# A change to a kernel

A Trainium2 kernel in Tile. Each change is traced through the code before it is run; then its result is given, and at the end why.

## The inputs

From the reference program:

~~~python
D_MODEL = 1024
BATCH = 1
SEQ = 1024
DEPTH = 1
DEC_BATCH = 1
DEC_SEQ = 32
PAST_LEN = 256
CHUNK = 64
HEAD_DIM = 64
H_MLSTM = 4
H_FOX = 8
G_GMLP = 4
D_MLSTM = H_MLSTM * HEAD_DIM
D_FOX = H_FOX * HEAD_DIM
D_GMLP = G_GMLP * HEAD_DIM
D_MIX = D_MLSTM + D_FOX + D_GMLP
MLP_CHUNK = 128
Q_BLOCK = 128
D_FF = ((8 * D_MODEL + 3 * 256 - 1) // (3 * 256)) * 256
IN_SIZES = (D_MLSTM, D_MLSTM, D_MLSTM, D_MLSTM, H_MLSTM, H_MLSTM, D_FOX, D_FOX, D_FOX, H_FOX, D_GMLP, D_GMLP)
N_IN = 4 * D_MLSTM + 2 * H_MLSTM + 3 * D_FOX + H_FOX + 2 * D_GMLP
ALPHA = (2 * DEPTH) ** 0.25
BETA = (8 * DEPTH) ** -0.25
LN_EPS = 1e-5
HN_EPS = 1e-6
FOX_SCALE = HEAD_DIM ** -0.5
kernel_name = "hybrid_mlstm_fox_gmlp_stream_step"
_drawn_inputs = setup_inputs
def setup_inputs(seed: int = 0) -> dict:
    key = jax.random.key(seed)
    ks = jax.random.split(key, 40)
    cnt = [0]
    def nk():
        cnt[0] += 1
        return ks[cnt[0] - 1]
    def nrm(shape, s=1.0):
        return s * jax.random.normal(nk(), shape, jnp.float32)
    def uni(shape, lo, hi):
        return jax.random.uniform(nk(), shape, jnp.float32, lo, hi)
    return {
        'x_prompt': nrm((BATCH, SEQ, D_MODEL)),
        'x_sample': nrm((DEC_BATCH, DEC_SEQ, D_MODEL)),
        'cache_fox_k': nrm((DEPTH, DEC_BATCH, PAST_LEN, H_FOX, HEAD_DIM)),
        'cache_fox_v': nrm((DEPTH, DEC_BATCH, PAST_LEN, H_FOX, HEAD_DIM)),
        'cache_fox_logf': jax.nn.log_sigmoid(3.5 + nrm((DEPTH, DEC_BATCH, PAST_LEN, H_FOX))),
        'state_mlstm_C': nrm((DEPTH, DEC_BATCH, H_MLSTM, HEAD_DIM, HEAD_DIM), 0.5),
        'state_mlstm_n': nrm((DEPTH, DEC_BATCH, H_MLSTM, HEAD_DIM), 0.5),
        'state_mlstm_m': nrm((DEPTH, DEC_BATCH, H_MLSTM)),
        'c_prompt': nrm((BATCH, D_MODEL)),
        'c_sample': nrm((DEC_BATCH, D_MODEL)),
        'w_ada': nrm((DEPTH, D_MODEL, 6 * D_MODEL), 0.5 * D_MODEL ** -0.5),
        'b_ada': nrm((DEPTH, 6 * D_MODEL), 0.05),
        'w_in': nrm((DEPTH, D_MODEL, N_IN), D_MODEL ** -0.5),
        'b_mlstm_i': nrm((DEPTH, H_MLSTM), 0.1),
        'b_mlstm_f': uni((DEPTH, H_MLSTM), 3.0, 6.0),
        'mlstm_norm_g': 1.0 + nrm((DEPTH, D_MLSTM), 0.05),
        'b_fox_f': uni((DEPTH, H_FOX), 2.0, 5.0),
        'gmlp_ln_g': 1.0 + nrm((DEPTH, D_GMLP), 0.05),
        'gmlp_ln_b': nrm((DEPTH, D_GMLP), 0.05),
        'gmlp_ws': nrm((DEPTH, G_GMLP, MLP_CHUNK, MLP_CHUNK), MLP_CHUNK ** -0.5),
        'gmlp_bs': 1.0 + nrm((DEPTH, G_GMLP, MLP_CHUNK), 0.1),
        'w_o': nrm((DEPTH, D_MIX, D_MODEL), BETA * D_MIX ** -0.5),
        'ln1_g': 1.0 + nrm((DEPTH, D_MODEL), 0.05),
        'ln1_b': nrm((DEPTH, D_MODEL), 0.05),
        'w_gate': nrm((DEPTH, D_MODEL, D_FF), D_MODEL ** -0.5),
        'w_up': nrm((DEPTH, D_MODEL, D_FF), D_MODEL ** -0.5),
        'w_down': nrm((DEPTH, D_FF, D_MODEL), BETA * D_FF ** -0.5),
        'ln2_g': 1.0 + nrm((DEPTH, D_MODEL), 0.05),
        'ln2_b': nrm((DEPTH, D_MODEL), 0.05),
    }
def setup_inputs(seed=0):
    import zlib
    import numpy as np
    out = dict(_drawn_inputs(seed))
    spreads = {}
    factors = {'cache_fox_logf': 31.829, 'mlstm_norm_g': 8.0, 'gmlp_bs': 3.118}
    for name, (base, spread) in spreads.items():
        noise = np.random.default_rng([zlib.crc32(name.encode()), seed]).standard_normal(out[name].shape)
        drawn = base * np.exp(spread * noise) if base else spread * noise
        out[name] = __import__('jax').numpy.asarray(drawn.astype(out[name].dtype))
    for name, factor in factors.items():
        out[name] = (out[name] * factor).astype(out[name].dtype)
    return out
~~~

## The kernel

This version passes the check below. Parts that the changes do not touch are left out, as marked.

~~~python
from contextlib import ExitStack
# ... lines 2 to 8 stand in the diff
ALU = mybir.AluOpType
AX = mybir.AxisListType
PSUM = bass.MemoryType.PSUM
DRAM = bass.MemoryType.DRAM
P = 128
# ... lines 14 to 16 left out
T = 1056
NS = 32
# ... lines 19 to 31 left out
HPA = 200
HPU = 3000
MLB = (1, 3, 5, 6, 7)
RESE = "pp"
ORDER = "q0 f0 q1 a f1 a q2 f2 k0 k1p s a q3 f3 a v q4 f4 a q5 f5 o a m0 q6 f6 a m1 q7 m2 f7 a m3"
# ... lines 37 to 48 stand in the diff
ALPHA = 2.0 ** 0.25
LN_EPS = 1e-5
HN_EPS = 1e-6
NEG = -1e30
def weave(*parts):
    parts = list(parts)
    while parts:
        for p in list(parts):
            if next(p, parts) is parts:
                parts.remove(p)
def f(ap):
    return ap.bitcast(F32)
class Kernel:
    def __init__(self, ctx, tc, d):
        self.ctx, self.tc, self.nc, self.d = ctx, tc, tc.nc, d
        self.n = 0
        self.adabufs = 2
        self.phase = "start"
    def pool(self, name, bufs=1, ctx=None, **kw):
        if "space" not in kw:
            kw["reuse_waits"] = "tile"
        return (ctx or self.ctx).enter_context(self.tc.tile_pool(name=name, bufs=bufs, **kw))
    def t(self, pool, shape, dt=F32, tag=None, bufs=None):
        self.n += 1
        kw = {} if bufs is None else {"bufs": bufs}
        return pool.tile(shape, dt, tag=tag, name=f"{self.phase}_{tag}_{self.n}", **kw)
    def load(self, out, in_):
        self.lastload = self.nc.sync.dma_start(out, in_)
        return self.lastload
    def store(self, out, in_):
        self.nc.sync.dma_start(out, in_)
    def weights(self, src, nk, ncol, eng=None, loaded=None):
# ... lines 81 to 83 left out
        for k0 in range(0, nk, step):
            w = step * ncol
            if loaded:
                raw = loaded[k0 // step]
            else:
                raw = self.t(self.wp, [P, 1056], F32, "raw", RAW)
                self.lastraw = self.load(raw[:, :w], src[:, k0 * ncol:k0 * ncol + w])
            hi = self.t(self.wp, [P, 1056], F32R, "whi", WB)
            lo = self.t(self.wp, [P, 1056], F32R, "wlo", WB)
            nc.scalar.copy(hi[:, :w], raw[:, :w])
            (eng or nc.vector).tensor_tensor(lo[:, :w], raw[:, :w], f(hi[:, :w]), ALU.subtract)
# ... lines 95 to 97 left out
    def gemm(self, ps, w, cols, xh, xl, start=True, stop=True, more=False):
        nc = self.nc
        n = len(w)
        for k in range(n):
            hi, lo = w[k][0][:, cols], w[k][1][:, cols]
# ... lines 103 to 105 left out
    def constants(self):
        nc, d = self.nc, self.d
        c = self.cst = self.pool("cst")
        t = lambda shape, tag, dt=F32: self.t(c, shape, dt, tag)
        self.colp = t([P, 92], "colp")
        self.ct = t([P, KT, 2], "ct")
        self.load(self.ct, d["cT"])
        self.ones32 = t([P, 32], "ones32")
# ... lines 114 to 131 stand in the diff
        nc.vector.memset(self.onesm, 1.0 / D)
# ... lines 133 to 141 stand in the diff
        e = t([P, KT, 2], "ce")
        nc.scalar.activation(e, self.ct, AF.Exp, scale=-1.0)
        nc.vector.tensor_scalar(e, e, 1.0, None, ALU.add)
# ... lines 145 to 167 stand in the diff
        pt = ps[:, 256:512]
        for half in range(2):
            nc.tensor.transpose(pt[:, half * P:(half + 1) * P], a[:, half * P:(half + 1) * P], self.ident)
        m = self.t(self.pada, [P, 4], F32, "adam", 2)
        nc.vector.tensor_reduce(m.rearrange("p (h j) -> p h j", h=2), pt.rearrange(
            "p (h g j) -> p h j g", h=2, g=4)[:, :, 0:2, :], AX.X, ALU.add)
        self.ada_end(u, m)
# ... lines 175 to 193 left out
    def h1(self, k, x):
# ... lines 195 to 199 left out
        for g in range(2):
# ... lines 201 to 203 left out
            nc.vector.tensor_tensor(lo[:, k, :], src, f(hi[:, k, :]), ALU.subtract)
        nc.scalar.copy(self.hs[:, k, 0:NS], h[:, S:])
        nc.vector.tensor_tensor(self.hs[:, k, NS:], h[:, S:], f(self.h1t[1][0][:, k, 512:]), ALU.subtract)
# ... lines 207 to 212 left out
    def fm_unit(self, src, evac, groups=(0, 1), eng=None):
        self.phase = "fm"
        w = self.weights(src, KT, P, eng)
        for o, n in self.ranges(groups):
            ps = self.t(self.pg, [P, 512], F32, "g")
            self.gemm(ps[:, :n], w, slice(0, P), *self.h1parts(o, n))
            evac(o, n, ps[:, :n])
    def fm_first(self, src):
        self.phase = "fm"
        parts = [(m, o, n) for o, n in ((0, 512), (512, 272), (784, 272)) for m in range(2)]
        banks = [self.t(p, [P, 512], F32, x) for p, x in
                 ((self.pg, "g"), (self.pg, "g"), (self.pg, "g"), (self.pss, "s"), (self.pss, "s"), (self.po, "o"))]
        a, x, raw = {}, {}, []
        def load(k):
            a[k] = self.ada_load(k, self.p0, "araw", AB)
            x[k] = self.h1_load(k)
        def load_w():
            i = len(raw)
            raw.append(self.t(self.wp, [P, 1056], F32, "raw", RAW))
            self.load(raw[i][:, :1024], src[:, 1024 * i:1024 * i + 1024])
# ... lines 233 to 235 left out
        self.ada(0, self.p0, "araw", AB, self.pt, "t", a[0])
        w = []
        for k in range(KT):
            if k < KT - 1:
# ... lines 240 to 242 left out
                self.ada(k + 1, self.p0, "araw", AB, self.pt, "t", a[k + 1])
            self.h1(k, x[k])
            self.phase = "fm"
            if k % 4 == 0:
                i = k // 4
                w += self.weights(src[:, 1024 * i:1024 * i + 1024], 4, 256, None, [raw[i]])
# ... lines 249 to 253 left out
        for (m, o, n), ps in zip(parts, banks):
# ... lines 255 to 258 left out
        for m in range(2):
            self.store(self.dmqk[:, m], out[m])
    def tm_unit(self, src, ncol, evac, tiles=range(9), eng=None):
        nc = self.nc
        self.phase = "tm"
        w = self.weights(src, KT, ncol, eng)
        for tt in tiles:
            ps = self.t(self.pg, [P, 512], F32, "g")
            for k in range(KT):
# ... lines 268 to 273 left out
                else:
                    if k:
                        nc.tensor.matmul(ps[:32, :ncol], self.hs[:, k, 0:NS], lo, start=False, stop=False)
                    nc.tensor.matmul(ps[:64, :ncol], self.hs[:, k, :], hi, start=k == 0, stop=k == 7)
                    if k == 0:
                        nc.tensor.matmul(ps[:32, :ncol], self.hs[:, k, 0:NS], lo, start=False, stop=False)
            if tt < 8:
                evac(tt, ps, P)
            else:
                tmp = self.t(self.sm, [NS, 264], F32, "tmsum", 1)
# ... lines 284 to 286 left out
                evac(tt, r, NS) if evac != self.evac_gmlp else evac(tt, r, NS, ps)
    def evac_v(self, half):
        nc = self.nc
        def evac(tt, ps, n):
# ... lines 291 to 298 stand in the diff
            self.store(self.d["o_v"][tt * P:(tt + 1) * P, cols], raw)
            hl = self.t(self.sm, [P, 4, 2, 64], F32R, "vhl", 2)
            src = ps[:, :256].rearrange("p (h e) -> p h e", h=4)
            nc.vector.tensor_copy(hl[:, :, 0, :], src)
            nc.vector.tensor_tensor(hl[:, :, 1, :], src, f(hl[:, :, 0, :]), ALU.subtract)
            self.store(self.dv[:, tt, 512 * half:512 * half + 512],
                       f(hl).rearrange("p h two e -> p (h two e)"))
        return evac
    def evac_raw(self, dst):
        nc = self.nc
        def evac(tt, ps, n):
            if tt < 8:
                raw = self.t(self.sm, [P, 256], F32, "traw", 2)
                nc.scalar.copy(raw, ps[:, :256])
                self.store(dst[:, tt, :], raw)
            else:
                self.store(dst[:n, tt, :], ps[:n, :256])
        return evac
    def rstd(self, out, var, eps, sp, tag, bufs=1):
# ... lines 318 to 320 left out
        v = self.t(sp, list(out.shape), F32, tag, bufs)
# ... lines 322 to 324 left out
    def evac_gv(self, tt, ps, n):
# ... lines 326 to 331 left out
        self.rstd(r[:n], mv[:n, 1:2], self.eps5[:n], self.sm, "brt")
        v = self.t(self.sm, [P, 256], F32, "traw", 2)
        nc.vector.tensor_scalar(v[:n], ps[:n, :256], mv[:n, 0:1], r[:n], ALU.subtract, ALU.mult)
        nc.gpsimd.tensor_tensor(v[:n], v[:n], self.rowg[:n, 0:256], ALU.mult)
        nc.gpsimd.tensor_tensor(v[:n], v[:n], self.rowg[:n, 256:512], ALU.add)
        self.store(self.dvn[:n, tt, :], v[:n])
        if tt == 8:
            self.store(self.d["o_vn"], v[:n])
    def evac_qk(self, h):
        nc = self.nc
        def evac(o, n, ps):
            hi = self.t(self.sm, [P, 272], F32R, "qkh", 3)
            lo = self.t(self.sm, [P, 272], F32R, "qkl", 2)
            kr = self.t(self.sm, [P, 272], F32, "qkr", 3)
            nc.scalar.activation(hi[:, :n], ps, AF.Copy, scale=self.qsc)
            nc.vector.scalar_tensor_tensor(lo[:, :n], ps, self.qsc, f(hi[:, :n]), ALU.mult, ALU.subtract)
            nc.gpsimd.tensor_tensor(kr[:, :n], f(hi[:, :n]), f(lo[:, :n]), ALU.add)
            self.store(self.dqh[h, :, o:o + n], f(hi[:, :n]))
# ... lines 350 to 356 stand in the diff
        def evac(o, n, ps):
            r = self.t(self.sm, [P, 272], F32, "qkr", 3)
            nc.scalar.activation(r[:, :n], ps, AF.Copy, scale=scale)
            self.store(self.dmqk[:, i, o:o + n], r[:, :n])
        return evac
    def gates(self):
        self.phase = "gates"
        nc, d = self.nc, self.d
        ctx = ExitStack()
        gp = self.pool("gates", ctx=ctx)
# ... lines 367 to 385 left out
        self.store(d["o_lf"].rearrange("(j p) h -> p j h", p=P), ls[:, 0:8, 4:12])
        self.store(d["o_lfs"], ls[:NS, 8, 4:12])
# ... lines 388 to 396 left out
        for j0 in (0, 4, 8):
            nj = min(4, 9 - j0)
            ps = self.t(self.pt, [P, 512], F32, "t")
            for j in range(nj):
                o = ps[:96, j * P:(j + 1) * P]
                nc.tensor.matmul(o, gs[:, j0 + j, :], self.tri, start=True, stop=False)
                nc.tensor.matmul(o, gl[:, j0 + j, :], self.ident, start=False, stop=True)
# ... lines 404 to 408 left out
        for j in range(8):
# ... lines 410 to 413 left out
            nc.vector.tensor_tensor(fr[64:72, 5, :], ft[64:72], f(fr[64:72, 4, :]), ALU.subtract)
            nc.vector.tensor_scalar(fr[64:72, 0:2, :], f(fr[64:72, 4:6, :]), -1.0, None, ALU.mult)
            nc.gpsimd.memset(f(fr[64:72, 2:4, :]), 1.0)
            self.store(self.dfs[:, :, j * P:(j + 1) * P], f(fr[64:72]))
        nc.vector.tensor_copy(self.sf[64:72, :], rb[64:72, 8, 0:NS])
# ... lines 419 to 443 left out
        nc.vector.tensor_copy(me[:, 8:9], M[:, 8, NS - 1:NS])
        self.store(d["o_m"], m0[:, 8:9])
        mes = t([4, 1], "mes")
        nc.vector.tensor_tensor(mes, me[:, 8:9], b[:, 8, NS - 1:NS], ALU.add)
        self.store(d["o_ms"], mes)
# ... lines 449 to 452 left out
        nc.vector.tensor_tensor(d0, m0x, me, ALU.subtract)
        self.store(self.dd0, d0)
        self.store(self.dM, M)
# ... lines 456 to 458 left out
        nc.vector.tensor_tensor(rs[32:36, 1:], m0x[:, 1:].unsqueeze(2).to_broadcast([4, 8, P]), M[:, 1:], ALU.subtract)
        nc.vector.scalar_tensor_tensor(rs[64:68], M, -1.0, b, ALU.mult, ALU.subtract)
        nc.vector.tensor_tensor(rs[96:100], rb[0:4], me.unsqueeze(2).to_broadcast([4, 9, P]), ALU.subtract)
        for j0 in (0, 4, 8):
            nj = min(4, 9 - j0)
            ps = self.t(self.pt, [P, 512], F32, "t")
            for j in range(nj):
                nc.tensor.transpose(ps[:, j * P:(j + 1) * P], rs[:, j0 + j, :], self.ident)
# ... lines 467 to 469 left out
        ctx.close()
# ... lines 471 to 485 left out
    def mlstm(self, j):
        self.phase = "mlstm"
# ... lines 488 to 512 left out
        self.phase = "mlstm"
        lean = self.nextm > 4
        w = mb if lean else t([P, 4, P], "mw")
        for h in range(4):
            nc.vector.scalar_tensor_tensor(w[:L, h, :L], mb[:L, h, :L], col[:L, 0, h:h + 1],
                                           self.maskbig[:L, :L], ALU.subtract, ALU.max)
# ... lines 519 to 525 left out
        self.phase = "mlstm"
        kt = self.t(self.pt, [P, 512], F32, "t")
        for i in range(2):
            nc.tensor.transpose(kt[:L, i * P:(i + 1) * P], qk[:, 2 + i, :L], self.ident)
        kw = t([P, 4, 64], "mkw")
        nc.vector.tensor_tensor(kw[:L], kt[:L, :256].rearrange("p (h e) -> p h e", h=4),
                                col[:L, 3, :].unsqueeze(2).to_broadcast([L, 4, 64]), ALU.mult)
        yield
        self.phase = "mlstm"
# ... lines 535 to 539 left out
        if j:
# ... lines 541 to 543 left out
            nc.vector.tensor_tensor(tot[:L], qi[:L, :260].rearrange("p (h e) -> p h e", h=4),
                                    col[:L, 1, :].unsqueeze(2).to_broadcast([L, 4, 65]), ALU.mult)
# ... lines 546 to 549 left out
        self.phase = "mlstm"
# ... lines 551 to 562 left out
        if j >= 7:
            oc, on = ("o_C", "o_n") if j == 7 else ("o_Cs", "o_ns")
            for a in range(2):
                r = slice(64 * a, 64 * a + 64)
                self.store(self.d[oc][r], C[r, :, 65 * a:65 * a + 64])
                self.store(self.d[on][r].unsqueeze(2), C[r, :, 65 * a + 64:65 * a + 65])
        yield
        self.phase = "mlstm"
# ... lines 571 to 574 left out
        bc = lambda x: x[:L].unsqueeze(2).to_broadcast([L, 4, 64])
# ... lines 576 to 581 left out
        nc.vector.tensor_tensor(hm[:L], hm[:L], bc(mu), ALU.subtract)
# ... lines 583 to 588 left out
        self.rstd(rs[:L], var[:L], self.eps6[:L], mx, "mrt")
# ... lines 590 to 592 left out
        self.phase = "mlstm"
        self.to_mix(hm.rearrange("p h e -> p (h e)"), j, L, 0, mx)
    def to_mix(self, x, j, L, k0, pool, bank=None):
        nc = self.nc
        ps = bank or self.t(self.pt, [P, 512], F32, "t")
        for i in range(2):
            nc.tensor.transpose(ps[:, i * P:i * P + L], x[:L, i * P:(i + 1) * P], self.ident[:L, :L])
# ... lines 600 to 603 left out
        self.store(self.dmix[c][:, k0:k0 + 2, o:o + L], s[:, :, :L])
    def evac_gmlp(self, tt, ps, n, bank=None):
# ... lines 606 to 620 left out
    def fox(self, h, chunks):
        self.phase = "fox"
# ... lines 623 to 626 left out
        b = self.foxbufs
        k1 = t([P, nk], F32R, "k1", b[0])
        qp = t([P, nq], F32R, "qp", b[1])
        k2 = t([68, nk], F32R, "k2", b[2])
# ... lines 631 to 639 left out
        self.load(f(k2[0:64]), self.dql[h, 64:128, :nk])
        self.load(f(k2[64:68]), self.dfs[h, 0:4, :nk])
        self.load(f(v), self.dv[:, :nb, h * P:(h + 1) * P])
        for tiles in chunks:
            o = tiles[0] * P - q0
            n = len(tiles) * P
            yield from self.fox_chunk(h, tiles, nk, n, k1, k2, qp[:, o:o + n], q2[:, o:o + n], v)
    def mixer_pool(self, name, ctx, bufs, **kw):
        self.mx = self.pool(name, ctx=ctx, **kw)
# ... lines 649 to 655 stand in the diff
        t = lambda shape, dt, tag, bufs: self.t(mx, shape, dt, tag, bufs)
        probs = []
        for i in tiles:
            n = (i + 1) * P
# ... lines 660 to 663 left out
            sums = self.t(mx, [P, 2], F32, "fsm", 3)
            pr = t([P, W], F32, "p", b[4])
            banks = []
            for x, (lo, hi) in enumerate(cuts):
# ... lines 668 to 670 left out
                nc.tensor.matmul(s[:, :w], q2[:, qc], k2[:, lo:hi], start=False, stop=True)
                if hi == n:
                    nc.vector.tensor_tensor_reduce(s[:, :w], s[:, :w], self.maskw[:, 512 - w:], -1.0,
                                                   mxs[:, 0:1] if x else -NEG, ALU.add, ALU.min, mxs[:, x:x + 1])
# ... lines 675 to 678 left out
            for x, (lo, hi) in enumerate(cuts):
                nc.scalar.activation(pr[:, lo:hi], banks[x][:, :hi - lo], AF.Exp, bias=m,
                                     scale=-1.0 if hi == n else 1.0, accum_out=sums[:, x:x + 1])
            if len(cuts) > 1:
                nc.vector.tensor_tensor(sums[:, 0:1], sums[:, 0:1], sums[:, 1:2], ALU.add)
            nc.vector.reciprocal(sums[:, 0:1], sums[:, 0:1])
            if FP[tiles[0] // 4]:
                nc.scalar.activation(pr[:, :n], pr[:, :n], AF.Copy, scale=sums[:, 0:1])
            else:
                nc.vector.tensor_scalar(pr[:, :n], pr[:, :n], sums[:, 0:1], None, ALU.mult)
            probs.append(pr)
            yield
            self.phase = "fox"
# ... lines 692 to 694 left out
        order = [0] + list(range(full, nb)) + list(range(1, full))
        step = 512 // nq
        held = None
        for x in range(0, nb, step):
            ps = self.t(self.pt, [P, 512], F32, "t")
            ph = t([P, 512], F32R, "pth", nph)
            pl = t([P, 512], F32R, "ptl", 2)
            at, blocks = 0, []
            for b in order[x:x + step]:
                first = max(0, b - tiles[0])
                for y in range(first, len(tiles)):
                    nc.tensor.transpose(ps[:, at + (y - first) * P:at + (y - first + 1) * P],
                                        probs[y][:, b * P:(b + 1) * P], self.ident)
                blocks.append((b, first * P, slice(at, at + nq - first * P)))
                at += nq - first * P
            nc.scalar.copy(ph[:, :at], ps[:, :at])
            nc.vector.tensor_tensor(pl[:, :at], ps[:, :at], f(ph[:, :at]), ALU.subtract)
            for b, lo, r in blocks:
# ... lines 713 to 719 left out
            self.phase = "fox"
        if held is not None:
            nc.tensor.matmul(o[:, :nq], v[:, 0, :], held[:, :nq], start=False, stop=True)
        tmp = t([64, nq], F32, "fo", 1)
# ... lines 724 to 727 left out
        o = tiles[0] * P - GO[c]
        self.store(self.dmix[c][64 * (h % 2):64 * (h % 2) + 64, 2 + h // 2, o:o + nq], r[:, :nq])
    def fox_sample(self):
        self.phase = "foxs"
# ... lines 732 to 738 stand in the diff
        nc.vector.tensor_copy(lp[:, :, 64:72], lf)
        ps = self.t(self.pt, [P, 512], F32, "t")
        for j in range(2):
            nc.tensor.matmul(ps[:96, j * P:(j + 1) * P], lp[:, j, :], self.tri, start=True, stop=True)
        fr = t([72, 2, N], "p", self.foxbufs[4])
# ... lines 744 to 746 left out
        nc.vector.tensor_scalar(F[:, PAST:], self.sf[64:72, :], F[:, PAST - 1:PAST], None, ALU.add)
        nc.vector.tensor_scalar(fr[64:72, 1, :], F, -1.0, None, ALU.mult)
        self.store(self.dsf, fr[64:72])
        q = t([66, 8, NS], "q2", self.foxbufs[1])
# ... lines 751 to 758 stand in the diff
        self.load(vc, d["cache_v"])
        for g in range(2):
            hs = slice(4 * g, 4 * g + 4)
            kc = t([66, 4, PAST], "k1", self.foxbufs[0])
# ... lines 763 to 766 left out
            for x in range(4):
                r = slice(32 * x, 32 * x + 32)
                nc.tensor.matmul(s[r, :PAST], q[:, 4 * g + x, :], kc[:, x, :], start=True, stop=True)
                nc.tensor.matmul(s[r, PAST:N], q[:, 4 * g + x, :], kn[:, 4 * g + x, :], start=True, stop=True)
            nc.vector.tensor_tensor(s[:, PAST:N], s[:, PAST:N], self.smask, ALU.add)
# ... lines 772 to 774 left out
            pr = t([P, N], "p", self.foxbufs[4])
# ... lines 776 to 778 left out
            ps = self.t(self.pt, [P, 512], F32, "t")
            for b in range(3):
                w = P if b < 2 else NS
                nc.tensor.transpose(ps[:w, b * P:(b + 1) * P], pr[:, b * P:b * P + w], self.ident)
            pT = t([P, 3, P], "pth", self.foxbufs[5])
            nc.scalar.copy(pT[:, 0:2, :].rearrange("p b q -> p (b q)"), ps[:, 0:256])
            nc.scalar.copy(pT[0:NS, 2, :], ps[0:NS, 256:384])
            o = self.t(self.po, [P, 512], F32, "o")
            for x in range(4):
                h = 4 * g + x
                r = slice(64 * (x % 2), 64 * (x % 2) + 64)
# ... lines 790 to 796 stand in the diff
            self.store(self.dmix[1][:, 2 + 2 * g:4 + 2 * g, 512:544], res)
    def ln_begin(self, eng, pivot=True, early=False):
        st = {"eng": eng, "pivot": pivot, "sum": False, "order": range(KT)}
        if early:
# ... lines 801 to 808 left out
    def ln_pivot(self, st, z, sl, pool=None, tag="t"):
        nc = self.nc
        ps = self.t(pool or self.pt, [P, 512], F32, tag)
# ... lines 812 to 814 left out
        nc.vector.tensor_tensor(z[:, 0, sl], z[:, 0, sl], st["pv"][:, sl], ALU.subtract)
# ... lines 816 to 829 left out
    def ln_stats(self, st, sl):
        nc = self.nc
        n = sl.stop - sl.start
        pm = self.t(self.pt, [P, 512], F32, "t")[:, :n]
        more = st.get("more", [])
        for i, x in enumerate([st["zs"][:, sl]] + [x for x, _ in more]):
            nc.tensor.matmul(pm, self.onesm, x, start=i == 0, stop=i == len(more))
        pq = self.t(self.pt, [P, 512], F32, "t")[:, :n]
        for i, x in enumerate([st["qs"][:, sl]] + [x for _, x in more]):
            nc.tensor.matmul(pq, self.onesm, x, start=i == 0, stop=i == len(more))
# ... lines 840 to 842 left out
        nc.vector.scalar_tensor_tensor(v, pq, self.epsa, v, ALU.add, ALU.subtract)
# ... lines 844 to 858 left out
    def wo_mix(self, c, ks, cuts=None):
        self.phase = f"wo{c}"
        nc = self.nc
        for a, b in cuts or MM[c]:
            for k in ks:
# ... lines 864 to 866 left out
                nc.vector.tensor_tensor(self.hl[c][a][:, k], r, f(self.hh[c][a][:, k]), ALU.subtract)
# ... lines 868 to 871 left out
    def wo(self, c, st, cuts, eng, res=None):
        self.phase = f"wo{c}"
# ... lines 874 to 878 left out
        for m in range(KT):
# ... lines 880 to 883 left out
            ps = [self.t(self.pg, [P, 512], F32, "g") for _ in cuts]
# ... lines 885 to 893 left out
    def sublayer_end(self, c, z, m, ps, gate, st, a, b):
        sl = slice(a, b)
        pivot = st and st["pivot"]
        if pivot and m:
            self.nc.gpsimd.tensor_tensor(z[:, m, sl], z[:, m, sl], st["pv"][:, sl], ALU.subtract)
# ... lines 899 to 906 left out
    def ln1(self, c, st, a, b):
        self.phase = f"lna{c}"
        nc, z, hh, hl, sl = self.nc, self.z[c], self.hh[c][a], self.hl[c][a], slice(a, b)
        r, e = self.ln_stats(st, sl)
        for k in range(KT):
            yield
            self.phase = f"lna{c}"
            zk = z[:, k, sl]
            nc.vector.tensor_tensor(zk, zk, e, ALU.subtract)
# ... lines 916 to 920 left out
            if c:
                self.store(self.dh[:, k, sl], h)
            nc.scalar.copy(hh[:, k], h)
            nc.vector.tensor_tensor(hl[:, k], h, f(hh[:, k]), ALU.subtract)
    def ln1_res(self, c):
        self.phase = f"lna{c}"
# ... lines 927 to 945 left out
    def up(self, c, j, act, pool, cuts, w=None):
        self.phase = f"up{c}"
# ... lines 948 to 950 left out
        for a, b in cuts:
            ps = []
            for i in range(2):
                p = self.t((self.pg, self.pu)[i], [P, 512], F32, self.utag[i])[:, :b - a]
# ... lines 955 to 957 left out
                if i == 0:
                    yield
                    self.phase = f"up{c}"
# ... lines 961 to 966 left out
            nc.vector.tensor_tensor(s, ps[0], s, ALU.mult)
            nc.vector.tensor_tensor(s, ps[1], s, ALU.mult)
            nc.scalar.copy(ah[:, a:b], s)
            self.lastal = nc.vector.tensor_tensor(al[:, a:b], s, f(ah[:, a:b]), ALU.subtract)
# ... lines 971 to 984 stand in the diff
        whole = [self.t(self.ph, [P, 4352], F32R, x, 1) for x in ("ah", "al")]
        self.T = [[x[:, i:i + 2176].rearrange("p (k n) -> p k n", k=4) for x in whole] for i in (0, 2176)]
        a, b = slice(0, 272), slice(272, 544)
        def rows(k):
            x, y = ((self.t(self.px, [P, 544], F32, "c", 2) for _ in range(2)) if k % 2 else
                    (f(self.t(self.px, [P, 544], F32R, z, 1)) for z in ("w2h", "w2l")))
# ... lines 991 to 995 left out
        for k in range(4):
            self.phase = "sup"
            x, y = ahead[k]
            with self.tc.issue_after(self.lastal.ins):
                tt(y[:, b], y[:, b], x[:, b], ALU.subtract)
                tt(x[:, b], x[:, a], x[:, b], ALU.subtract)
                stt(x[:, a], x[:, a], -1.0, y[:, b], ALU.mult, ALU.subtract)
                stt(y[:, a], x[:, a], -1.0, y[:, a], ALU.mult, ALU.subtract)
            for z, (h, l) in zip((x, y), self.T):
                nc.scalar.copy(h[:, k], z)
                tt(l[:, k], z, f(h[:, k]), ALU.subtract)
# ... lines 1007 to 1009 left out
    def corner_store(self):
        for i, x in enumerate(self.whole):
            self.store(self.dx[:, i], f(x[:, 0:4, 256:512]))
    def corner_load(self):
        for i, x in enumerate(self.whole):
            self.load(f(x[:, 0:4, 256:512]), self.dx[:, i])
    def sup_operand0(self):
        nc = self.nc
        tt, stt = nc.vector.tensor_tensor, nc.vector.scalar_tensor_tensor
        self.T0 = ([self.t(self.pT, [P, 4, 512], F32R, x, 1) for x in ("th", "tl")],
                   [self.t(self.pT, [P, 4, 256], F32R, x, 1) for x in ("uh", "ul")])
        a, b = slice(0, 256), slice(256, 512)
        ys = [f(self.t(self.px, [P, 512], F32R, "w2h", 1)), f(self.t(self.px, [P, 512], F32R, "w2l", 1)),
              self.t(self.px, [P, 512], F32, "c", 1), self.t(self.px, [P, 512], F32, "raw2", 1)]
        (th, tl), (uh, ul) = self.T0
        for k in range(4):
            self.phase = "sup"
            x, y = self.t(self.p2, [P, 544], F32, "sil", SIL)[:, :512], ys[k]
            for q, o in ((k, x), (k + 4, y)):
                nc.scalar.activation(o, self.z[0][:, q], AF.Identity, bias=self.modcol("sh2", q)[0],
                                     scale=self.modcol("sc2", q)[0])
            tt(y[:, b], y[:, b], x[:, b], ALU.subtract)
            tt(x[:, b], x[:, a], x[:, b], ALU.subtract)
            stt(x[:, a], x[:, a], -1.0, y[:, b], ALU.mult, ALU.subtract)
            stt(y[:, a], x[:, a], -1.0, y[:, a], ALU.mult, ALU.subtract)
            nc.scalar.copy(th[:, k], x)
            tt(tl[:, k], x, f(th[:, k]), ALU.subtract)
            nc.scalar.copy(uh[:, k], y[:, b])
            tt(ul[:, k], y[:, b], f(uh[:, k]), ALU.subtract)
            yield
        yield
        self.phase = "sup"
        h, l = self.whole
        for k in range(4):
            nc.scalar.copy(h[:, k, b], ys[k][:, a])
            tt(l[:, k, b], ys[k][:, a], f(h[:, k, b]), ALU.subtract)
        yield
    def sup(self, c, j, act, pool):
        self.phase = f"sup{c}"
# ... lines 1049 to 1053 left out
        raw = [self.t(self.wp, [P, 1056], F32, "raw", RAW)[:, :1024] for _ in range(2)]
        raw.append(self.t(self.px, [P, 512], F32, "raw2", 1))
        self.load(raw[0], self.d["w_gu"][j][:, :1024])
        self.load(raw[1], self.dp[j].rearrange("p b n -> p (b n)"))
        self.lastraw = self.load(raw[2], self.d["w_gu"][j][:, 1536:])
        lo, hi = slice(0, 512), slice(512, 1024)
        def split(h, l, x):
            nc.scalar.copy(h, x)
            tt(l, x, f(h), ALU.subtract)
            return [(h[:, k * P:k * P + P], l[:, k * P:k * P + P]) for k in range(x.shape[1] // P)]
        big = lambda x: split(*(self.t(self.wp, [P, 1056], F32R, y, WB)[:, :1024] for y in ("whi", "wlo")), x)
        w1 = big(raw[0])
        add = (nc.vector if c else nc.gpsimd).tensor_tensor
        add(raw[0][:, lo], raw[0][:, lo], raw[1][:, hi], ALU.add)
        add(raw[0][:, hi], raw[0][:, hi], raw[0][:, lo], ALU.add)
        w3 = big(raw[0])
        w4 = big(raw[1])
        w2 = split(*(self.t(self.px, [P, 512], F32R, x, 1) for x in ("w2h", "w2l")), raw[2])
# ... lines 1072 to 1079 left out
        def bank():
            self.nbank += 1
            i = self.nbank % 2
            return self.t((self.pg, self.pu)[i], [P, 512], F32, self.utag[i])[:, :n]
        prod = lambda ps, w, x, start=True: self.gemm(ps, w, slice(0, P), *x, start, True, not start)
        small = lambda: self.t(self.p2, [P, 272], F32, "tmp", 4)[:, :n]
        part = lambda: self.t(self.px, [P, 272], F32, "u", 2) if c else small()
        ct = self.t(self.px, [P, 2 * n], F32, "c", 1 + c)
# ... lines 1088 to 1099 left out
        self.phase = f"sup{c}"
# ... lines 1101 to 1118 left out
        self.lastal = tt(al, ct, f(ah), ALU.subtract)
        yield
        self.phase = f"sup{c}"
    def last_weights(self, dst, units):
# ... lines 1123 to 1126 left out
        for i, (hi, lo) in zip(units, dst):
            raw = self.t(self.wp, [P, 1056], F32, "raw", RAW)
            self.load(raw[:, :w], self.d["w_dn"][i][:, j0 * 256:(j0 + nj) * 256])
            nc.scalar.copy(hi, raw[:, :w])
            (nc.gpsimd if LWE else nc.vector).tensor_tensor(lo, raw[:, :w], f(hi), ALU.subtract)
            out[i] = [(hi[:, k * 256:(k + 1) * 256], lo[:, k * 256:(k + 1) * 256]) for k in range(nj)]
        return out
    def pivot(self, c):
        st = self.ln_begin(self.nc.gpsimd, early=True)
        st["pivot"] = False
        self.phase = f"dn{c}"
        for a, b in MM[c]:
            self.ln_pivot(st, self.z[c], slice(a, b), self.pg, "g")
            for m in range(1, KT):
                z = self.z[c][:, m, a:b]
                st["eng"].tensor_tensor(z, z, st["pv"][:, a:b], ALU.subtract)
        return st
    def down(self, c, g, act, cuts, st=None, kept=None):
        j0, nj = GROUPS[g]
        for m in st["order"] if st else range(KT):
            self.phase = f"dn{c}"
# ... lines 1148 to 1151 left out
            for a, b in cuts:
                p = self.t((self.pg, self.pu)[m % 2], [P, 512], F32, self.utag[m % 2])
# ... lines 1154 to 1156 left out
    def ln2_end(self, c, st, a, b):
        self.phase = f"lnb{c}"
        nc, z = self.nc, self.z[c]
        r, e = self.ln_stats(st, slice(a, b))
        for k0, k1 in ((0, 4), (4, 6), (6, 7), (7, 8)):
            zk = z[:, k0:k1, a:b]
            for x, op in ((e, ALU.subtract), (r, ALU.mult)):
                nc.vector.tensor_tensor(zk, zk, x.unsqueeze(1).to_broadcast([P, k1 - k0, b - a]), op)
            for k in range(k0, k1):
# ... lines 1166 to 1168 left out
                if k % 2 or k >= 6:
                    self.store(self.d["o_yT"][q:k + 1, :, GO[c] + a:GO[c] + b].rearrange("k p n -> p k n"),
                               z[:, q:k + 1, a:b])
    def ln2(self, c, st, a, b):
        self.phase = f"lnb{c}"
        nc, z = self.nc, self.z[c]
        r, e = self.ln_stats(st, slice(a, b))
        for k in range(KT):
            yield
            self.phase = f"lnb{c}"
            zk = z[:, k, a:b]
            g, o = self.colp[:, 64 + k:65 + k], self.colp[:, 72 + k:73 + k]
            nc.vector.tensor_tensor(zk, zk, e, ALU.subtract)
# ... lines 1182 to 1184 left out
            if k % 2 or k0 == k and k >= 6 and c:
                self.store(self.d["o_yT"][k0:k + 1, :, GO[c] + a:GO[c] + b].rearrange("k p n -> p k n"),
                           z[:, k0:k + 1, a:b])
    def mixers(self):
        self.fox_sample()
        for h in range(8):
# ... lines 1191 to 1194 left out
            weave(*parts)
    def run(self):
# ... lines 1197 to 1205 left out
        self.dvn = t([P, 9, 256], "dvn")
        self.dfs = t([8, 6, S], "dfs")
        self.dsf = t([8, 2, PAST + NS], "dsf")
        self.dM = t([4, 9, P], "dM")
# ... lines 1210 to 1220 stand in the diff
        s3 = ExitStack()
        self.pss = self.pool("pss", NB[2], ctx=s3, space=PSUM)
        self.po = self.pool("po", 1, ctx=s3, space=PSUM)
        self.wp = self.pool("wp")
        self.constants()
        s1, s6 = ExitStack(), ExitStack()
        self.p1 = self.pool("p1", ctx=s1, side="right")
        self.sm = self.pool("sm", 2, ctx=s1, side="right")
        p1a = self.pool("p1a", ctx=s6, side="right")
        self.h1t = [[self.t(p, [P, KT, n], F32R, x) for x in ("h1h", "h1l")] for p, n in zip((p1a, self.p1), GN)]
        self.hs = self.t(self.p1, [P, KT, 2 * NS], F32R, "hs")
# ... lines 1232 to 1239 left out
        self.p0 = self.pada = self.pool("p0", ctx=s0)
        self.c32 = self.t(self.cst, [P, KT, 32], F32, "c32")
        nc.vector.memset(self.c32, 0.0)
        nc.vector.tensor_copy(self.c32[:, :, 0:2], self.cs)
        self.fm_first(w2[0])
        s0.close()
        after = ExitStack()
# ... lines 1247 to 1250 left out
        for g in range(4):
            nc.gpsimd.tensor_tensor(self.wsp[:, g, :], self.wsp[:, g, :], self.tri, ALU.mult)
        sl = ExitStack()
        self.pl = self.pada = self.pool("pl", ctx=sl)
        w1 = d["w_in_v"]
        rest = list(range(16, 20)) + list(range(8, 16))
        def more(n):
            for u in rest[:n]:
                self.ada(u, self.pl, "late", 1, self.pt, "t")
# ... lines 1260 to 1288 left out
        for x in ORDER.split():
            if x[0] in "fm" and HPA:
                with tc.high_priority(HPA):
                    weave(*[iter(emit(y)) for y in x.split("+")])
            else:
                weave(*[iter(emit(y)) for y in x.split("+")])
# ... lines 1295 to 1300 left out
        self.ph = self.pool("ph", ctx=s8)
# ... lines 1302 to 1309 left out
        for h in range(QD, PRE):
            self.fm_unit(w3[2 + h], self.evac_qk(h), (1,))
        s6.close()
        self.wo_mix(0, self.KORDER[6:], MM[0][:1])
# ... lines 1314 to 1320 stand in the diff
            self.wo(0, st, (cut,), nc.vector)
        self.operand(0, self.ph)
        for a, b in MM[0]:
# ... lines 1324 to 1333 stand in the diff
        self.mixers()
        s7.close()
        s5 = ExitStack()
        pa = self.pool("pa0", ctx=s5)
        s9 = ExitStack()
        self.pT = self.pool("pT", ctx=s9)
        self.px = self.pool("px", ctx=s9)
        self.pu, self.utag = self.pg, "gg"
# ... lines 1342 to 1344 left out
        for g, (j0, nj) in enumerate(GROUPS):
            if g == WOB:
                s4.close()
                s3.close()
                self.pu, self.utag = self.pool("pu", 3, space=PSUM), "gu"
                self.pn = self.pool("pn2", side="right")
                pb = self.pb = self.pool("pb", side="right")
                weave(self.up(0, j0 + 1, act, pa, FC[0]))
                self.operand(1, pb)
                with tc.issue_after(self.lastz.ins):
                    self.wo_mix(1, self.KORDER)
                stb = self.ln_begin(nc.gpsimd)
                self.wo(1, stb, MM[1], nc.vector, pb)
                self.operand(1, pb)
                def norm():
                    for a, b in MM[1]:
                        yield from self.ln1(1, stb, a, b)
                def fill():
                    for j in range(j0 + 2, j0 + nj):
                        yield from self.up(0, j, act, pa, FC[0])
# ... lines 1365 to 1377 stand in the diff
                self.corner_load()
            self.down(0, g, act, FC[0])
            if g == WOB - 2:
                st = self.pivot(0)
# ... lines 1382 to 1390 left out
        self.px = self.pool("px1")
# ... lines 1392 to 1397 left out
        for g, (j0, nj) in enumerate(GROUPS):
            for j in range(j0 + (g > 0), min(j0 + nj + (g < last), FF - TS)):
                if j >= SJ:
                    weave(self.sup(1, j, act, pa))
                    norm(2)
                    continue
                if j == 2:
                    weave(operand)
# ... lines 1406 to 1418 left out
        lw = [self.up_weights(j) for j in range(FF - TS, FF)]
        for half, (a, b) in enumerate(MM[1][::-1]):
            for j, lwj in zip(range(FF - TS, FF), lw):
                weave(self.up(1, j, (act, act2)[half], pa, ((a, b),), lwj))
# ... lines 1423 to 1430 left out
            else:
                weave(self.ln2(1, st, a, b))
def build(tc, d):
    with ExitStack() as ctx:
        Kernel(ctx, tc, d).run()
_OUTS = {
    "o_yT": (8, 128, 1056), "o_kT": (8, 64, 1056), "o_v": (1024, 512), "o_vs": (32, 512),
# ... lines 1438 to 1440 left out
def _layout(inputs):
    import numpy as np
# ... lines 1443 to 1450 left out
    wa = g["w_ada"][0].reshape(1024, 6, 8, 128)
# ... lines 1452 to 1454 left out
    a["w_ada"] = units(wa, 256)
    ba = g["b_ada"][0].reshape(6, 8, 128)
    ba = np.concatenate([np.stack([ba[p], ba[q]], axis=1).reshape(16, 128) for p, q in pairs] + [ba[2], ba[5]], axis=0)
    cols = [ba.T]
    for n in ("ln1_g", "ln1_b", "ln2_g", "ln2_b"):
        cols.append(g[n][0].reshape(8, 128).T)
    cols.append(g["gmlp_bs"][0].T)
    cols.append(np.zeros((128, 8), ba.dtype))
    a["colp"] = np.concatenate(cols, axis=1)
# ... lines 1464 to 1485 left out
def _collect(r):
    import numpy as np
# ... lines 1488 to 1492 left out
    out = (y[None, :1024], y[None, 1024:], k[None, None, :1024], v, r["o_lf"].reshape(1, 1, 1024, 8),
           *state(r["o_C"], r["o_n"], r["o_m"]),
           k[None, None, 1024:], r["o_vs"].reshape(1, 1, 32, 8, 64), r["o_lfs"].reshape(1, 1, 32, 8),
           *state(r["o_Cs"], r["o_ns"], r["o_ms"]), r["o_vn"].reshape(1, 1, 32, 256))
    return tuple(np.ascontiguousarray(z) for z in out)
def program(arrays):
    import concourse.bacc as bacc
# ... lines 1500 to 1513 left out
~~~

## The check

Each version is built for the chip and then run in the instruction-level simulator with its race detector on. The run must end, and the outputs must be finite and agree with the reference within bounds. A version can fail by a data race, a semaphore race, a deadlock, NaN or inf, wrong values, a read of memory that it has not written, or a refusal by the build. The simulator fills memory that was never written with NaN and refuses most reads of bytes that still belong to an earlier tile. Tile gives a tile its slot at its first write; tiles of one tag take their slots in the order in which the code first writes them, while other ready work may be reordered; a deadlock over slots is found when the kernel is built.

## Change 1, to the kernel above

~~~diff
--- before.py
+++ after.py
@@ -2,7 +2,7 @@
 import concourse.bass as bass
 import concourse.tile as tile
 from concourse import mybir
-from concourse.masks import make_causal_mask, make_identity, make_upper_triangular
+from concourse.masks import make_identity, make_upper_triangular
 F32 = mybir.dt.float32
 F32R = mybir.dt.float32r
 AF = mybir.ActivationFunctionType
@@ -37,12 +37,12 @@
 GENG = (0, 1, 1, 0)
 FC = (((0, 512),), MM[1])
 FP = (0, 1)
-MX1 = (1, 1, 1, 1, 3, 2)
+MX1 = (2, 1, 1, 1, 3, 2)
 RAW = 3
 WB = 3
 FF = 22
 SJ = 3
-SJ0 = 3
+SJ0 = 4
 SE0 = 18
 SIL = 1
 TS = 1
@@ -114,18 +114,17 @@
         nc.vector.memset(self.ones32, 1.0)
         nc.scalar.preload_act_table_set("natural_log_exp_and_others")
         self.one = self.ones32[:, 0:1]
-        self.eps5 = t([P, 1], "eps5")
+        four = t([P, 4], "four")
+        self.eps5 = four[:, 0:1]
         nc.vector.memset(self.eps5, LN_EPS)
-        self.epsa = t([P, 1], "epsa")
+        self.epsa = four[:, 1:2]
         nc.vector.memset(self.epsa, LN_EPS / ALPHA ** 2)
-        self.eps6 = t([P, 1], "eps6")
+        self.eps6 = four[:, 2:3]
         nc.vector.memset(self.eps6, HN_EPS)
         self.ident = t([P, P], "ident")
         make_identity(nc, self.ident)
         self.tri = t([P, P], "tri")
         make_upper_triangular(nc, self.tri)
-        self.maskneg = t([P, P], "maskneg")
-        make_causal_mask(nc, self.maskneg, NEG)
         self.maskbig = t([P, P], "maskbig")
         nc.vector.tensor_scalar(self.maskbig, self.tri, NEG, -NEG, ALU.mult, ALU.add)
         self.onesm = t([P, P], "onesm")
@@ -133,9 +132,11 @@
         self.ones8 = t([P, P], "ones8")
         nc.vector.memset(self.ones8, 1.0 / P)
         self.smask = t([P, NS], "smask")
-        for q in range(4):
-            nc.vector.tensor_copy(self.smask[32 * q:32 * q + 32, :], self.maskneg[0:32, 0:NS])
-        self.qsc = t([P, 1], "qsc")
+        nc.vector.tensor_tensor(self.smask[0:32], self.tri[0:32, 0:NS], self.ident[0:32, 0:NS], ALU.subtract)
+        nc.vector.tensor_scalar(self.smask[0:32], self.smask[0:32], NEG, None, ALU.mult)
+        for q in range(1, 4):
+            nc.vector.tensor_copy(self.smask[32 * q:32 * q + 32, :], self.smask[0:32, 0:NS])
+        self.qsc = four[:, 3:4]
         nc.vector.memset(self.qsc[0:64, :], 0.125)
         nc.vector.memset(self.qsc[64:128, :], 1.0)
         self.cs = t([P, KT, 2], "cs")
@@ -145,23 +146,32 @@
         nc.vector.reciprocal(e, e)
         nc.vector.tensor_tensor(self.cs, self.ct, e, ALU.mult)
         self.mod = t([P, 24, 2, 2], "mod")
-        self.qks = t([P, 8, NS], "qks")
-        self.vs = t([NS, 512], "vs")
         self.sf = t([72, NS], "sf")
     def ada_load(self, u, pool, tag, bufs):
         self.phase = "ada"
         raw = self.t(pool, [P, 2048], F32, tag, bufs)
         self.load(raw, self.d["w_ada"][u])
         return raw
+    def ada_pieces(self, u, where):
+        self.phase = "ada"
+        pool, tags = where
+        n = 2048 // len(tags)
+        raw = [self.t(pool, [P, n], F32, x, 1) for x in tags]
+        for i, x in enumerate(raw):
+            self.load(x, self.d["w_ada"][u][:, n * i:n * i + n])
+        self.ada(u, None, None, 1, self.pg, "g", raw)
     def ada(self, u, pool, tag, bufs, ppool, ptag, loaded=None):
         raw = loaded if loaded is not None else self.ada_load(u, pool, tag, bufs)
+        if not isinstance(raw, list):
+            raw = [raw]
+        n = 8 // len(raw)
         self.phase = "ada"
         nc = self.nc
         ps = self.t(ppool, [P, 512], F32, ptag)
         with self.tc.high_priority(HPU):
             for k in range(KT):
                 r = slice(32 * (k % 4), 32 * (k % 4) + 32)
-                nc.tensor.matmul(ps[r, :256], self.c32[:, k, :], raw[:, k * 256:(k + 1) * 256],
+                nc.tensor.matmul(ps[r, :256], self.c32[:, k, :], raw[k // n][:, k % n * 256:k % n * 256 + 256],
                                  start=k < 4, stop=k >= 4)
         a = self.t(self.pada, [P, 272], F32, "tmp", self.adabufs)[:, :256]
         nc.scalar.copy(a, ps[:, :256])
@@ -291,8 +301,8 @@
             nc.vector.tensor_copy(self.G[:n, tt, 8 * half:8 * half + 8], ps[:n, 256:264])
             cols = slice(256 * half, 256 * half + 256)
             if tt == 8:
-                nc.vector.tensor_copy(self.vs[:, cols], ps[:n, :256])
-                self.store(self.d["o_vs"][:, cols], self.vs[:, cols])
+                self.store(self.d["o_vs"][:, cols], ps[:n, :256])
+                self.store(self.dvs[:, cols], ps[:n, :256])
                 return
             raw = self.t(self.sm, [P, 256], F32, "traw", 2)
             nc.scalar.copy(raw, ps[:, :256])
@@ -350,7 +360,7 @@
             self.store(self.dql[h, :, o:o + n], f(lo[:, :n]))
             self.store(self.d["o_kT"][h, :, o:o + n], kr[64:, :n])
             if o + n == T:
-                nc.gpsimd.tensor_copy(self.qks[:, h, :], kr[:, n - NS:n])
+                self.store(self.dqs[:, h], kr[:, n - NS:n])
         return evac
     def evac_mqk(self, i, scale):
         nc = self.nc
@@ -649,7 +659,8 @@
         self.foxbufs = bufs
         self.maskw = self.t(self.mx, [P, 512], F32, "maskw", 1)
         self.nc.gpsimd.memset(self.maskw[:, 0:384], 0.0)
-        self.nc.gpsimd.tensor_copy(self.maskw[:, 384:512], self.maskneg)
+        self.nc.gpsimd.tensor_tensor(self.maskw[:, 384:512], self.tri, self.ident, ALU.subtract)
+        self.nc.gpsimd.tensor_scalar(self.maskw[:, 384:512], self.maskw[:, 384:512], NEG, None, ALU.mult)
     def fox_chunk(self, h, tiles, W, nq, k1, k2, qp, q2, v):
         nc, mx, b = self.nc, self.mx, self.foxbufs
         nb = tiles[-1] + 1
@@ -732,7 +743,7 @@
         nc, d = self.nc, self.d
         t = lambda shape, tag, bufs=1, dt=F32: self.t(self.mx, shape, dt, tag, bufs)
         N = PAST + NS
-        lf = t([P, 2, 8], "lfc")
+        lf = t([P, 2, 8], "fo")
         self.load(lf, d["cache_lf"])
         lp = t([P, 2, 96], "q2", self.foxbufs[1])
         nc.gpsimd.memset(lp, 0.0)
@@ -751,8 +762,10 @@
         kn = t([66, 8, NS], "qp", self.foxbufs[1])
         for x in (q, kn):
             nc.vector.memset(x[64:66], 1.0)
-        nc.vector.tensor_copy(kn[0:64], self.qks[64:128])
-        nc.vector.tensor_copy(q[0:64], self.qks[0:64])
+        self.load(kn[0:64], self.dqs[64:128])
+        self.load(q[0:64], self.dqs[0:64])
+        vs = t([NS, 512], "k2", self.foxbufs[2])
+        self.load(vs, self.dvs)
         self.load(kn[64:65], self.dsf[:, 1, PAST:].unsqueeze(0))
         self.load(q[65:66], self.dsf[:, 0, PAST:].unsqueeze(0))
         vc = t([P, 2, 512], "v", self.foxbufs[3])
@@ -790,7 +803,7 @@
                 oc = slice(32 * (x // 2), 32 * (x // 2) + 32)
                 for b in range(3):
                     w = P if b < 2 else NS
-                    vv = vc[:, b, 64 * h:64 * h + 64] if b < 2 else self.vs[:, 64 * h:64 * h + 64]
+                    vv = vc[:, b, 64 * h:64 * h + 64] if b < 2 else vs[:, 64 * h:64 * h + 64]
                     nc.tensor.matmul(o[r, oc], vv, pT[:w, b, 32 * x:32 * x + 32], start=b == 0, stop=b == 2)
             res = t([P, 2, NS], "fo")
             nc.scalar.copy(res, o[:, :64].rearrange("p (i q) -> p i q", i=2))
@@ -971,14 +984,14 @@
             yield
             self.phase = f"up{c}"
     def sums(self, after=None):
-        i = self.nsum
+        i, o = self.nsum, self.sumorder
         self.nsum += 1
         blocks = lambda j: self.d["w_gu"][j].rearrange("p (b n) -> p b n", b=4)
-        if i < FF:
+        if i < len(o):
             with self.tc.issue_after((after or self.lastload).ins):
-                self.store(self.dp[i], blocks(i)[:, 2:3].to_broadcast([P, 2, 512]))
-        if SJ <= i - 1 < FF:
-            self.nc.gpsimd.dma_start(self.dp[i - 1], blocks(i - 1)[:, 0:4:3], accum_op=ALU.add)
+                self.store(self.dp[o[i]], blocks(o[i])[:, 2:3].to_broadcast([P, 2, 512]))
+        if 0 <= i - 1 < len(o):
+            self.nc.gpsimd.dma_start(self.dp[o[i - 1]], blocks(o[i - 1])[:, 0:4:3], accum_op=ALU.add)
     def sup_operand(self):
         nc = self.nc
         tt, stt = nc.vector.tensor_tensor, nc.vector.scalar_tensor_tensor
@@ -1210,11 +1223,14 @@
         self.dd0 = t([4, 9], "dd0")
         self.nbank = 0
         self.dx = t([P, 2, 4, 256], "dx")
+        self.dqs = t([P, 8, NS], "dqs")
+        self.dvs = t([NS, 512], "dvs")
         self.dh = t([P, KT, GN[1]], "dh")
         self.dp = {j: t([P, 2, 512], f"dp{j}") for j in range(SJ, FF)}
         self.T = []
         self.nextm = 4
-        self.nsum = SJ
+        self.nsum = 0
+        self.sumorder = [*range(SJ0, FF), *range(SJ, SJ0)]
         self.dmix = [t([P, KT, GN[c]], f"dmix{c}") for c in range(2)]
         self.pg = self.pool("pg", NB[0], space=PSUM)
         self.pt = self.pool("pt", NB[1], space=PSUM)
@@ -1314,7 +1330,6 @@
         self.wo_mix(0, self.KORDER, MM[0][1:])
         s7 = ExitStack()
         self.pn = self.pool("pn", ctx=s7)
-        pq = self.pool("pq", ctx=s7)
         self.ln_consts()
         st = self.ln_begin(nc.gpsimd)
         for cut in MM[0]:
@@ -1324,10 +1339,7 @@
             weave(self.ln1(0, st, a, b))
         for h in range(PRE, 8):
             self.fm_unit(w3[2 + h], self.evac_qk(h), (1,))
-            self.ada(16 + h, pq, "late", 2, self.pt, "t")
         self.ln1_res(0)
-        self.sums()
-        self.sums()
         s1.close()
         s4 = ExitStack()
         self.mixer_pool("mx1", s4, MX1, side="right")
@@ -1365,13 +1377,15 @@
                 weave(fill(), norm())
                 continue
             for j in range(j0 + (g > 0), j0 + nj + (g < last)):
-                if j and self.nsum <= FF:
+                if j and self.nsum <= len(self.sumorder):
                     self.sums(self.lastraw)
                 if j < SJ0:
                     weave(self.up(0, j, act, pa, FC[0]))
+                    self.ada_pieces(20 + j, ((self.pT, ("th",)), (self.pT, ("tl",)), (self.pT, ("uh", "ul")),
+                                             (self.px, ("w2h", "w2l", "c", "raw2")))[j])
+                    if j == SJ0 - 1:
+                        weave(self.sup_operand0())
                 else:
-                    if j == SJ0:
-                        weave(self.sup_operand0())
                     weave(self.sup(0, j, act, pa))
             if g == WOB - 1:
                 s9.close()
~~~

### Trace

1. The diff, in order.
- The import of `make_causal_mask` goes.
- `MX1[0]` goes from 1 to 2 (tag `k1`). `SJ0` goes from 3 to 4 and `SJ` stays 3.
- `eps5`, `epsa`, `eps6` and `qsc` become columns of one tile `four`.
- `maskneg` goes. `smask` and `maskw` are built from `tri - ident`.
- `qks` and `vs` leave SBUF. DRAM tiles `dqs` and `dvs` take their place.
- `ada_pieces` is new, and `ada` accepts a list of pieces.
- `evac_v` and `evac_qk` store to DRAM. `fox_sample` loads them back, with `vs` under tag `k2` and `lf` under tag `fo`.
- `sums` walks `sumorder`, with `nsum` starting at 0.
- `pq`, its ada calls and two early `self.sums()` calls go.
- The first feed-forward loop calls `ada_pieces(20 + j)` for j < 4 and `sup_operand0` at j = 3.

2. `four` is [P, 4]. Columns 0 to 2 get a full memset. Column 3 gets 0.125 on 0:64 and 1.0 on 64:128. The four columns are disjoint and all are written in `constants`, before any evacuation reads them. This closes.

3. Is the mask the same? `tri` is 1 on and above the diagonal: the inclusive prefix sums and `maskbig` (0 where `tri` is 1) need that. `tri - ident` is 1 strictly above it, and times NEG gives -1e30 there and zero elsewhere. `smask[0:32]` is written before the three copies to quadrants 1 to 3. Both inputs of the subtract start at partition 0, so the two-quadrant VectorE hazard does not arise. `maskw` is made on GpSimd in SBUF, which is legal. The mask closes.

4. `evac_v` at tt == 8 stores `ps[:n, :256]`. Is that PSUM, which a DMA cannot reach, as the Trainium skill's PSUM page says? `tm_unit` passes `r` on the sample tile, after creating the [32, 264] SBUF tile `tmsum`, and passes `ps` separately only for gmlp. `evac_raw` already stores the same argument by DMA. `r` is therefore on the SBUF side. Both halves write `dvs[:, 0:256]` and `dvs[:, 256:512]`, which covers all 512 columns.

5. `dqs[:, h]` gets `kr[:, 240:272]` at o + n = 1056, shape [128, 32]. Heads 0 to 7 all finish before `self.mixers()`. The loads [64, 8, 32] match `kn[0:64]` and `q[0:64]`. Rows 64:66 are memset, and single rows are then overwritten as before. `vs` is 2 KiB in a `k2` slot sized by nk = 1024 (4 KiB), and no printed line in `fox_sample` takes another `k2`. `lf` is last read, in the printed lines, by the copy into `lp`, before `res` takes `fo`. These close.

6. `ada_pieces`: u = 20 and 21 use one piece of 2048 each, so n = 8 and the index is `raw[0][:, k*256:]`. u = 22 has two pieces of 1024, n = 4: k = 7 reads piece 1, columns 768:1024. u = 23 has four pieces of 512, n = 2: k = 7 reads piece 3, columns 256:512. The shapes match `th`/`tl` (4 x 512), `uh`/`ul` (4 x 256) and the four [P, 512] tags of `px`. Each piece is consumed by its matmuls before `sup_operand0` needs the slot, in code order, so no slot cycle forms. The assignment of `pada` for this phase is left out.

7. Could `down(0, 0)` use gate units 22 and 23 before they exist? The former code ran `sup_operand0` at j = 3, reading `self.z[0]`, which `down` changes. For that version to be right, j = 3 must lie in the g = 0 loop, ahead of `down(0, 0)`. The new calls for j = 0 to 3 lie there too. `sup_operand0` overwrites `whole` after `up(0, 3)`, the last early `up`. This closes.

8. `sums`: `sumorder` is 4, 5, ..., 21, 3, length 19. Call i stores `dp[o[i]]` and accumulates into `dp[o[i-1]]`. At j = 1, i = 0: store `dp[4]`. At j = 2: store 5, accumulate 4. At j = 4, i = 3: store 7, accumulate 6. `sup(0, 4)` then reads a completed `dp[4]`. A middle trip, j = 10: i = 9, store 13, accumulate 12, and `sup` reads 10. The start is sound.

9. Does the end reach unit 3? `dp[3]` is stored at i = 18 (the 19th call) and accumulated at i = 19 (the 20th). Printed calls occur only at j = 1, 2, ... in the first feed-forward loop, one per trip. So j = 19 and j = 20 are needed.

10. How far does j run there? At g == WOB the branch ends in `continue`, skipping `self.sums` and `down(0, g)`. The group before it has already closed `pT` and run `corner_load`. The WOB branch makes j0+1 and then `range(j0 + 2, j0 + nj)`, never j0+nj, while a later group would begin at its own j0+1. WOB is thus the last group. The preceding loop ends at j = L, the last group's j0. `fill` has work only if nj >= 3, so L <= 22 - 3 = 19. That allows at most 19 calls. The accumulation into `dp[3]` never runs there, and for L <= 18 the store of `dp[3]` does not run either.

11. What was L? `GROUPS` is left out. The old version began at `nsum` = 3 and made two calls early, so j = 1 had i = 5. Unit 20, the last that `sup(1, j)` reads below FF - TS = 21, completed at i = 21, j = 17. Unit 21 completed at j = 18. `SE0 = 18` suggests L = 18. The new version then makes calls i = 0 to 17: the last stores `dp[21]` and accumulates `dp[20]`. `dp[3]` has no writer.

12. Is `dp[3]` read? The second loop runs `if j >= SJ: weave(self.sup(1, j, act, pa))`, SJ = 3. `sup` does `self.load(raw[1], self.dp[j]...)` with j = 3. Under the old order `dp[3]` was first in line; now it is last. A further `sums` call could stand in a left-out line of the second half. None is printed.

13. Weighing. Masks, DRAM detours and ada pieces close. The riskiest of these, the gate units, closes through the position of j = 3. The fault met first is the load of `dp[3]` in `sup(1, 3)`. With L = 18 or less it reads a DRAM tile that nothing wrote, on every schedule. With L = 19 it would hold an incomplete sum and give wrong values. The forecast is a read of unwritten memory.

Verdict before the run: it reads memory that it has not written, or goes out of bounds (chance of passing: 17 in 100).

### Result

The version produced NaN or inf.

~~~text
NonfiniteError: start_dp3_16_72 has 131072 nan elements, 100%
~~~

## Trying a fix

Steps 9 to 12 found it: `start_dp3_16_72` is `dp[3]`, last in `sumorder`, and its 131072 elements (128 x 2 x 512, 100%) were never stored. Likely calls 18 and 19 are missing; draining the order before the second pass supplies both, whatever `GROUPS` holds.

~~~diff
--- before.py
+++ after.py
@@ -1403,4 +1403,6 @@
         pa = self.pool("pa1")
         act = {}
+        while self.nsum <= len(self.sumorder):
+            self.sums()
         self.px = self.pool("px1")
         operand = self.sup_operand()
~~~

With 18 calls made, the loop makes i = 18 (store `dp[3]`, accumulate `dp[21]`) and i = 19 (accumulate `dp[3]`), both ahead of the load in `sup(1, 3)`, and Tile orders the three on that tile. No SBUF or PSUM is added. The issue edge points back to an earlier load, so a cycle is unlikely. What remains is a fault in the second pass that the NaN hid, such as a left-out reader of changed state. Chance of passing: 85 in 100.

The patched version passed the check.

The pass bears out that `dp[3]` lacked its store and its accumulate. The added loop cures this; the version was not run on a chip. That exactly calls 18 and 19 were missing, and the forecast's "With 18 calls made", rest on the left-out `GROUPS`; the loop's condition does not. It gives up the spread of the last calls over the trips. Two early `self.sums()` calls could serve instead if 18 is right.

## Why change 1 failed

The deciding rule comes from the check: memory never written holds NaN, so each DRAM tile needs its store ahead of its first load. For the right values `dp[3]` also needs its accumulate, after the store and ahead of that load. Before the change `nsum` started at `SJ`, so the first of the two early `self.sums()` calls stored unit 3 and the second accumulated into it.

On a chip the code would load whatever bytes `dp[3]` held, so harm follows from the code (not run).

The trace in hindsight. The trace reached the real cause; the check reported it as NaN, where the trace forecast a read of unwritten memory.

Steps 9 and 12 decided it, with the count of calls in steps 10 and 11. Step 10 rested on `GROUPS` and `WOB`, which are left out, and on the assumption that `fill` has work. Step 11's "`SE0 = 18` suggests L = 18" was a guess. Step 4's SBUF side for `r` rested on left-out lines.

The 100% NaN settles the doubt in step 13: the store had not run before the read, so the L = 19 case of an incomplete sum is excluded. It also answers step 12's doubt about an unseen further call: none stored the unit in time. The patched version passed with the remaining calls made before the second loop.

To carry over. When a change reorders work that is issued one unit per loop trip with a one-trip lag, count the calls still made, including removed early calls and branches that `continue`, and check that the unit moved to the end gets both its store and its accumulate before its first reader.
